# A change to a kernel

A Trainium2 kernel in raw Bass for eight cores. Each change is traced through the code before it is run; then its result is given, and at the end why.

## The reference

~~~python
import jax, jax.numpy as jnp
from jax import lax
import numpy as np
D_MODEL = 1024
BATCH = 32
SEQ = 2048
DEPTH = 2
HEAD_DIM = 64
N_Q_HEADS = 16
N_KV_HEADS = 4
GQA_GROUP = N_Q_HEADS // N_KV_HEADS
ATTN_WIDTH = N_Q_HEADS * HEAD_DIM
KV_WIDTH = N_KV_HEADS * HEAD_DIM
WINDOW = 128
BLOCK = WINDOW
CONV_WIDTH = D_MODEL
CONV_K = 3
D_FF = 4 * D_MODEL
RMS_EPS = 1e-6
NEG_INF = -1e30
IN_SPLIT_SIZES = (ATTN_WIDTH, KV_WIDTH, KV_WIDTH, CONV_WIDTH, CONV_WIDTH, CONV_WIDTH, D_MODEL, D_MODEL)
IN_COLS = sum(IN_SPLIT_SIZES)
kernel_name = "hybrid_swa_sink_alibi_shortconv_gated_block"
def rmsnorm(x, g):
    xf = x.astype(jnp.float32)
    y = xf * lax.rsqrt(jnp.mean(xf * xf, axis=-1, keepdims=True) + RMS_EPS)
    return (y * g.astype(jnp.float32)).astype(x.dtype)
def alibi_slopes():
    h = np.arange(1, N_Q_HEADS + 1, dtype=np.float32)
    return jnp.asarray(np.power(np.float32(2.0), -8.0 * h / N_Q_HEADS), dtype=jnp.float32)
def sliding_window_sink_attention(q, k, v, sinks):
    B, S = q.shape[0], q.shape[1]
    nblk = S // BLOCK
    qb = q.reshape(B, nblk, BLOCK, N_KV_HEADS, GQA_GROUP, HEAD_DIM)
    kb = k.reshape(B, nblk, BLOCK, N_KV_HEADS, HEAD_DIM)
    vb = v.reshape(B, nblk, BLOCK, N_KV_HEADS, HEAD_DIM)
    pad = ((0, 0), (1, 0), (0, 0), (0, 0), (0, 0))
    k_band = jnp.concatenate([jnp.pad(kb[:, :-1], pad), kb], axis=2)
    v_band = jnp.concatenate([jnp.pad(vb[:, :-1], pad), vb], axis=2)
    qb = jnp.moveaxis(qb, 1, 0)
    k_band = jnp.moveaxis(k_band, 1, 0)
    v_band = jnp.moveaxis(v_band, 1, 0)
    r = jnp.arange(BLOCK)[:, None]
    j = jnp.arange(2 * BLOCK)[None, :]
    dist = BLOCK + r - j
    in_window = (dist >= 0) & (dist < WINDOW)
    slopes = alibi_slopes().reshape(N_KV_HEADS, GQA_GROUP)
    bias = -slopes[:, :, None, None] * dist.astype(jnp.float32)[None, None]
    sink = sinks.astype(jnp.float32).reshape(1, N_KV_HEADS, GQA_GROUP, 1, 1)
    scale = HEAD_DIM ** -0.5
    def one_block(args):
        qi, ki, vi, i = args
        s = jnp.einsum('bqhgd,bkhd->bhgqk', qi, ki, preferred_element_type=jnp.float32) * scale + bias
        valid = in_window & ((i - 1) * BLOCK + j >= 0)
        s = jnp.where(valid, s, NEG_INF)
        m = jnp.maximum(jnp.max(s, axis=-1, keepdims=True), sink)
        p = jnp.exp(s - m)
        denom = jnp.sum(p, axis=-1, keepdims=True) + jnp.exp(sink - m)
        return jnp.einsum('bhgqk,bkhd->bqhgd', (p / denom).astype(vi.dtype), vi)
    out = lax.map(one_block, (qb, k_band, v_band, jnp.arange(nblk)))
    return jnp.moveaxis(out, 0, 1).reshape(B, S, ATTN_WIDTH)
def gated_short_conv(b_gate, c_gate, u, conv_w, conv_b):
    y = c_gate * u
    z = lax.conv_general_dilated(
        y, conv_w[:, None, :], window_strides=(1,), padding=[(CONV_K - 1, 0)],
        dimension_numbers=('NWC', 'WIO', 'NWC'), feature_group_count=CONV_WIDTH)
    return b_gate * (z + conv_b)
def setup_inputs(seed: int = 0) -> dict:
    key = jax.random.key(seed)
    ks = jax.random.split(key, 18)
    f32 = jnp.float32
    nrm = lambda k, shape, s: jax.random.normal(k, shape, f32) * s
    return {
        "x": nrm(ks[0], (BATCH, SEQ, D_MODEL), 1.0),
        "g_mix": 1.0 + nrm(ks[1], (DEPTH, D_MODEL), 0.02),
        "w_in": nrm(ks[2], (DEPTH, D_MODEL, IN_COLS), D_MODEL ** -0.5),
        "b_gates": nrm(ks[3], (DEPTH, 2 * D_MODEL), 0.02),
        "sinks": nrm(ks[4], (DEPTH, N_Q_HEADS), 1.0),
        "w_attn_out": nrm(ks[5], (DEPTH, ATTN_WIDTH, D_MODEL), ATTN_WIDTH ** -0.5),
        "conv_w": nrm(ks[6], (DEPTH, CONV_K, CONV_WIDTH), CONV_K ** -0.5),
        "conv_b": nrm(ks[7], (DEPTH, CONV_WIDTH), 0.02),
        "w_conv_out": nrm(ks[8], (DEPTH, CONV_WIDTH, D_MODEL), CONV_WIDTH ** -0.5),
        "w_o": nrm(ks[9], (DEPTH, D_MODEL, D_MODEL), D_MODEL ** -0.5),
        "g_mlp": 1.0 + nrm(ks[10], (DEPTH, D_MODEL), 0.02),
        "w_up": nrm(ks[11], (DEPTH, D_MODEL, D_FF), D_MODEL ** -0.5),
        "w_down": nrm(ks[12], (DEPTH, D_FF, D_MODEL), D_FF ** -0.5),
        "g_final": 1.0 + nrm(ks[13], (D_MODEL,), 0.02),
    }
def reference(x, g_mix, w_in, b_gates, sinks, w_attn_out, conv_w, conv_b, w_conv_out, w_o,
              g_mlp, w_up, w_down, g_final):
    B, S, _ = x.shape
    split_idx = list(np.cumsum(IN_SPLIT_SIZES)[:-1])
    for l in range(DEPTH):
        h = rmsnorm(x, g_mix[l])
        proj = jnp.einsum('bsd,dc->bsc', h, w_in[l])
        q, k, v, cb, cc, cu, ga, gc = jnp.split(proj, split_idx, axis=-1)
        q = q.reshape(B, S, N_Q_HEADS, HEAD_DIM)
        k = k.reshape(B, S, N_KV_HEADS, HEAD_DIM)
        v = v.reshape(B, S, N_KV_HEADS, HEAD_DIM)
        y_attn = jnp.einsum('bse,ed->bsd', sliding_window_sink_attention(q, k, v, sinks[l]), w_attn_out[l])
        y_conv = jnp.einsum('bse,ed->bsd', gated_short_conv(cb, cc, cu, conv_w[l], conv_b[l]), w_conv_out[l])
        gate_a = jax.nn.sigmoid(ga + b_gates[l, :D_MODEL])
        gate_c = jax.nn.sigmoid(gc + b_gates[l, D_MODEL:])
        merged = gate_a * y_attn + gate_c * y_conv
        x = x + jnp.einsum('bsd,de->bse', merged, w_o[l])
        h2 = rmsnorm(x, g_mlp[l])
        u = jnp.square(jax.nn.relu(jnp.einsum('bsd,df->bsf', h2, w_up[l])))
        x = x + jnp.einsum('bsf,fd->bsd', u, w_down[l])
    return rmsnorm(x, g_final)
~~~

## The kernel

This version passes the check below.

~~~python
import numpy as np
import ml_dtypes
import concourse.bass as bass
import concourse.mybir as mybir
from concourse.bass_utils import run_bass_kernel_spmd
F32 = mybir.dt.float32
BF16 = mybir.dt.bfloat16
AF = mybir.ActivationFunctionType
ALU = mybir.AluOpType
D = 1024
KC = 8
T = 512
NBLK = 4
L_FULL = 2
SEQ = 2048
N_CORES = 8
NQH = 16
HD = 64
EPS = 1e-6
NWSLOT = 5
NPSB = 8
SPASS = (1, 2, 0, 1, 2)
XP = 4
WP = 4
TDMA = 3
OQ, OK_, OV, OCB, OCC, OCU, OGA, OGC = 0, 1024, 1280, 1536, 2560, 3584, 4608, 5632
HE = [0, 1, 2, 3, 8, 9, 10, 11]
HO = [4, 5, 6, 7, 12, 13, 14, 15]
def _win_perm():
    cols = []
    for c in range(8):
        cols += list(range(OQ + HE[c] * 64, OQ + HE[c] * 64 + 64))
        cols += list(range(OQ + HO[c] * 64, OQ + HO[c] * 64 + 64))
    cols += list(range(OK_, OK_ + 256))
    cols += list(range(OV, OV + 256))
    for i in range(8):
        cols += list(range(OCC + 128 * i, OCC + 128 * i + 128))
        cols += list(range(OCU + 128 * i, OCU + 128 * i + 128))
        cols += list(range(OCB + 128 * i, OCB + 128 * i + 128))
        cols += list(range(OGC + 128 * i, OGC + 128 * i + 128))
    cols += list(range(OGA, OGA + 1024))
    return np.asarray(cols, dtype=np.int64)
MQ, MKV, MC, MGA = 0, 1024, 1536, 5632
def _tile_catalogue():
    t = [("win", 0, MQ, 512), ("win", 0, MQ + 512, 512), ("win", 0, MKV, 512)]
    t += [("win", 0, MC + 512 * i, 512) for i in range(8)]
    t += [("wco", 0, 512 * jg, 512) for jg in range(2)]
    for jg in range(2):
        t += [("win", 0, MGA + 512 * jg, 512), ("wao", 0, 512 * jg, 512)]
    t += [("wo", 0, 512 * og, 512) for og in range(2)]
    t += [("wup", 0, 512 * fg, 512) for fg in range(8)]
    t += [("wdn", 1024 * kq, 512 * og, 512) for og in range(2) for kq in range(4)]
    return t
T512 = _tile_catalogue()
TIDX = {k: i for i, k in enumerate(T512)}
class Prog:
    ENG = ["pe", "act", "dve", "pool", "sp"]
    def __init__(self):
        self.q = {e: [] for e in self.ENG}
        self.cnt = {}
        self.seen = {e: {} for e in self.ENG}
        self.lastw = {}
        self.readers = {}
    def op(self, eng, fn, reads=(), writes=(), inc=True, dma=None):
        deps = {}
        def add(t):
            if t is None:
                return
            s, v = t
            if v > deps.get(s, 0):
                deps[s] = v
        for r in reads:
            add(self.lastw.get(r))
        for w in writes:
            add(self.lastw.get(w))
            rd = self.readers.get(w)
            if rd:
                for s, v in rd.items():
                    add((s, v))
        waits = []
        seen = self.seen[eng]
        for s, v in deps.items():
            if s == "pe" and eng == "pe":
                continue
            if v > seen.get(s, 0):
                waits.append((s, v))
                seen[s] = v
        if dma is not None:
            self.cnt[dma] = self.cnt.get(dma, 0) + 16
            tok = (dma, self.cnt[dma])
            incspec = (dma, 16)
        elif inc:
            self.cnt[eng] = self.cnt.get(eng, 0) + 1
            tok = (eng, self.cnt[eng])
            incspec = (eng, 1)
        else:
            tok = (eng, self.cnt.get(eng, 0) + 1)
            incspec = None
        self.q[eng].append((waits, fn, incspec))
        for r in reads:
            rd = self.readers.setdefault(r, {})
            if tok[1] > rd.get(tok[0], 0):
                rd[tok[0]] = tok[1]
        for w in writes:
            self.lastw[w] = tok
            self.readers[w] = {}
        return tok
    def final_wait(self, eng, toks):
        waits = []
        for s, v in toks:
            if v > self.seen[eng].get(s, 0):
                waits.append((s, v))
                self.seen[eng][s] = v
        self.q[eng].append((waits, None, None))
    def sem_keys(self):
        return list(self.cnt.keys())
def build_program(ntiles, depth, tiles_per_seq=4, dbg=None):
    nc = bass.Bass("TRN2", target_bir_lowering=False)
    L = depth
    dt = nc.dram_tensor
    N512 = len(T512)
    x_d = dt("x", [ntiles, 128, KC * T], F32, kind="ExternalInput").ap()
    out_d = dt("out", [ntiles, 128, KC * T], F32, kind="ExternalOutput").ap()
    w512_d = dt("w512", [L, N512, 128, KC * 512], F32, kind="ExternalInput").ap()
    NPV = L * 64 + 8
    pvec_d = dt("pvec", [128, NPV], F32, kind="ExternalInput").ap()
    sink_d = dt("sinkb", [128, L * 16], F32, kind="ExternalInput").ap()
    etab_d = dt("etab", [128, 2 * 16 * 128], F32, kind="ExternalInput").ap()
    idb_d = dt("identb", [128, 128], BF16, kind="ExternalInput").ap()
    scr512 = dt("wscr512", [L, N512, 128, KC * 512], BF16, kind="Internal").ap()
    sb = nc.alloc_sbuf_tensor
    big = sb("big", [128, 32, T], BF16)
    xT = sb("xT", [128, 2, KC, T], F32)
    hb = sb("hb", [128, KC, T], BF16)
    mbuf = sb("mbuf", [128, KC, T], F32)
    kT = sb("kT", [128, L, 2, 5 * 128], BF16)
    Vt = sb("Vt", [128, L, 5, 4 * 65], BF16)
    etab = sb("etab_s", [128, 2, 16, 128], F32)
    PT = sb("PT", [128, 4, 1024], BF16)
    sexp = sb("sexp", [128, 4, T], F32)
    ccs = sb("ccs", [128, T], F32)
    yb = sb("yb", [128, 2, T + 2], F32)
    zb = sb("zb", [128, 2, T], F32)
    yh = sb("yh", [128, L, 8, 2], F32)
    attn_n = sb("attn_n", [128, 3, D], BF16)
    den = sb("den", [128, 2, 8], F32)
    rden = sb("rden", [128, 2, 8], F32)
    wk = sb("wk", [128, 5, T], F32)
    ssb = sb("ssb", [128, T], BF16)
    mse = sb("mse", [128, T], F32)
    rst = sb("rst", [128, 3, T], F32)
    wbuf = sb("wbuf", [128, NWSLOT, KC, 512], BF16)
    pvec = sb("pvec_s", [128, NPV], F32)
    hbias = sb("hbias", [128, L, 16], F32)
    sexpk = sb("sinkexp", [128, L * 16], F32)
    epsc = sb("epsc", [128, 1], F32)
    identb = sb("identb_s", [128, 128], BF16)
    ones = sb("ones", [128, 128], BF16)
    psf = nc.alloc_psum_tensor("psf", [128, NPSB, 512], F32)
    P = Prog()
    P.sbuf_left = nc.sbuf_bytes_remaining
    def col(name, l, c):
        base = {"g_mix": 0, "g_mlp": 8, "b_ga": 16, "b_gc": 24, "cw0": 32, "cw1": 40, "cw2": 48, "cb": 56}[name]
        o = l * 64 + base + c
        return pvec[:, o:o + 1]
    def gfin(c):
        o = L * 64 + c
        return pvec[:, o:o + 1]
    PV_, SK_, ET_, ID_, ON_, EP_, HBI_ = [("c", i) for i in range(7)]
    def emit_xload(t, pieces=XP, after=()):
        b = t % 2
        n = KC // pieces
        for p in range(pieces):
            P.op("sp", lambda e, t=t, b=b, p=p, n=n: e.dma_start(
                out=xT[:, b, p * n:(p + 1) * n, :].rearrange("q a n -> q (a n)"),
                in_=x_d[t, :, p * n * T:(p + 1) * n * T]),
                reads=after, writes=[("xT", b, p * n + i) for i in range(n)], dma=("xl", b, p))
    P.op("sp", lambda e: e.dma_start(out=pvec[:], in_=pvec_d), writes=[PV_], dma=("cst", 0))
    emit_xload(0, KC)
    X0 = [("xT", 0, KC - 1)]
    P.op("sp", lambda e: e.dma_start(out=sexpk[:], in_=sink_d), reads=X0, writes=[SK_], dma=("cst", 1))
    P.op("sp", lambda e: e.dma_start(out=identb[:], in_=idb_d), reads=X0, writes=[ID_], dma=("cst", 2))
    P.op("sp", lambda e: e.dma_start(out=etab[:].rearrange("p a h q -> p (a h q)"), in_=etab_d), reads=X0, writes=[ET_], dma=("cst", 3))
    P.q["sp"][-1][0].append((("w", 1), 16))
    P.op("dve", lambda e: e.memset(ones[:], 1.0), writes=[ON_])
    P.op("dve", lambda e: e.memset(epsc[:], EPS), writes=[EP_])
    P.op("dve", lambda e: e.memset(Vt[:], 1.0), writes=[("V", l, s) for l in range(L) for s in range(5)])
    for l in range(L):
        P.op("dve", lambda e, l=l: e.tensor_scalar(hbias[:, l, :], pvec[:, l * 64 + 16:l * 64 + 32], 0.5, None, ALU.mult),
             reads=[PV_], writes=[HBI_])
    wtiles = []
    sp_at = []
    cur = {"t": 0}
    def wget(kind, l, r0, c0, ncol):
        i = len(wtiles)
        slot = i % NWSLOT
        res = ("w", slot)
        rd = dict(P.readers.get(res, {}))
        wtiles.append(((kind, l, r0, c0, ncol), slot, rd, cur["t"]))
        fill = i // NWSLOT + 1
        P.lastw[res] = (res, 16 * fill)
        P.readers[res] = {}
        P.cnt[res] = 16 * fill
        if i == 0:
            for p in range(WP - 1):
                P.lastw[("wf", p)] = (("wf", p), 16)
                P.cnt[("wf", p)] = 16
        sp_at.append(len(P.q["sp"]))
        return slot
    def emit_weight_dmas():
        seen = P.seen["pool"]
        q = P.q["pool"]
        st_cnt = {}
        stored = {}
        stores = []
        def need(s, v, waits):
            if v > seen.get(s, 0):
                waits.append((s, v))
                seen[s] = v
        nth = {}
        for i, ((kind, l, r0, c0, ncol), slot, rd, t_) in enumerate(wtiles):
            idx = TIDX[(kind, r0, c0, ncol)]
            scr = scr512[l, idx]
            srcf = w512_d[l, idx]
            key = (l, idx)
            if key not in nth:
                nth[key] = len(nth)
            fill = i // NWSLOT + 1
            waits = []
            for s, v in rd.items():
                need(s, v, waits)
            if i in (1, 2):
                need(("xl", 0, KC // 2 * i - 1), 16, waits)
            if st_cnt.get(slot, 0):
                need(("ws", slot), st_cnt[slot], waits)
            dst = wbuf[:, slot, :, 0:ncol]
            if key in stored:
                need(stored[key][0], stored[key][1], waits)
                s_ = scr.rearrange("p (kc n) -> p kc n", kc=KC)
            else:
                s_ = srcf.rearrange("p (kc n) -> p kc n", kc=KC)
            np_ = WP if i == 0 else 1
            n_ = KC // np_
            for p in range(np_):
                q.append((waits if p == 0 else [], (lambda e, dst=dst, s_=s_, p=p, n_=n_: e.dma_start(
                    out=dst[:, p * n_:(p + 1) * n_, :], in_=s_[:, p * n_:(p + 1) * n_, :])),
                    (("w", slot) if p == np_ - 1 else ("wf", p), 16)))
            if key not in stored and t_ == (1 if nth[key] < 10 else SPASS[nth[key] % len(SPASS)]):
                st_cnt[slot] = st_cnt.get(slot, 0) + 16
                P.cnt[("ws", slot)] = st_cnt[slot]
                stored[key] = (("ws", slot), st_cnt[slot])
                d_ = scr.rearrange("p (kc n) -> p kc n", kc=KC)
                stores.append((sp_at[max(i - 1, 0)], ([(("w", slot), 16 * fill)], (lambda e, dst=dst, d_=d_: e.dma_start(
                    out=d_, in_=dst)), (("ws", slot), 16))))
        for at, item in reversed(stores):
            P.q["sp"].insert(at, item)
    psstate = {"n": 0, "ring": list(range(NPSB))}
    def psget():
        r = psstate["ring"]
        b = r[psstate["n"] % len(r)]
        psstate["n"] += 1
        return b
    rr = {}
    def ring(name, n):
        v = rr.get(name, 0)
        rr[name] = v + 1
        return v % n
    def mm(b, lhsT, rhs, start, stop, reads, inc):
        P.op("pe", lambda e: e.matmul(psf[:, b, :], lhsT, rhs, start=start, stop=stop),
             reads=reads, writes=[("ps", b)], inc=inc)
    def mm_group(b, slot, c0, src):
        for kc in range(KC):
            ap, res = src(kc)
            mm(b, wbuf[:, slot, kc, c0:c0 + 128], ap, kc == 0, kc == KC - 1, [("w", slot), res], kc == KC - 1)
    def mm_outer(bs, slot, src):
        for kc in range(KC):
            ap, res = src(kc)
            p = kc * WP // KC
            wres = ("wf", p) if len(wtiles) == 1 and p < WP - 1 else ("w", slot)
            for c, b in enumerate(bs):
                mm(b, wbuf[:, slot, kc, c * 128:(c + 1) * 128], ap, kc == 0, kc == KC - 1,
                   [wres, res], kc == KC - 1)
    def bigc(i):
        return big[:, i, :]
    H0, Q0, CV0, AT0 = 0, 8, 16, 24
    def s_hb(kc):
        return hb[:, kc, :], ("hb", kc)
    def s_h0(kc):
        return bigc(H0 + kc), ("big", H0 + kc)
    def s_cv(kc):
        return bigc(CV0 + kc), ("big", CV0 + kc)
    def s_at(kc):
        return bigc(AT0 + kc), ("big", AT0 + kc)
    def stat_chunk(xb, kc):
        acc = sexp[:, 0, :]
        if kc == 0:
            P.op("act", lambda e: e.activation(acc, xT[:, xb, kc, :], AF.Square),
                 reads=[("xT", xb, kc)], writes=[("sx", 0)])
            return
        s = 1 + ring("sq", 3)
        P.op("act", lambda e: e.activation(sexp[:, s, :], xT[:, xb, kc, :], AF.Square),
             reads=[("xT", xb, kc)], writes=[("sx", s)])
        if kc == KC - 1:
            P.op("dve", lambda e: e.tensor_tensor(ssb[:], acc, sexp[:, s, :], ALU.add),
                 reads=[("sx", 0), ("sx", s)], writes=[("ssb",)])
        else:
            P.op("dve", lambda e: e.tensor_tensor(acc, acc, sexp[:, s, :], ALU.add),
                 reads=[("sx", 0), ("sx", s)], writes=[("sx", 0)])
    def stat_mm():
        b = psget()
        mm(b, ones[:], ssb[:], True, True, [ON_, ("ssb",)], True)
        return b
    def stat_fin(b, r, power):
        P.op("act", lambda e: e.activation(mse[:], psf[:, b, :], AF.Ln, bias=epsc[:, 0:1], scale=1.0 / D),
             reads=[("ps", b), EP_], writes=[("mse",)])
        P.op("act", lambda e: e.activation(rst[:, r, :], mse[:], AF.Exp, scale=power),
             reads=[("mse",)], writes=[("rst", r)])
    R1, R2, RF = 0, 1, 2
    def norm_chunk(dst, dres, xb, kc, g, r):
        P.op("dve", lambda e: e.scalar_tensor_tensor(dst, xT[:, xb, kc, :], g, rst[:, r, :], ALU.mult, ALU.mult),
             reads=[("xT", xb, kc), ("rst", r), PV_], writes=[dres])
    def h_ahead(xb, kc):
        norm_chunk(hb[:, kc, :], ("hb", kc), xb, kc, col("g_mix", 0, kc), R1)
    def emit_final(t, pieces):
        xb = t % 2
        for kc in range(KC):
            norm_chunk(xT[:, xb, kc, :], ("xT", xb, kc), xb, kc, gfin(kc), RF)
            if (kc + 1) % (KC // pieces) == 0:
                n = KC // pieces
                k0 = kc + 1 - n
                P.op("sp", lambda e, k0=k0, n=n: e.dma_start(
                    out=out_d[t, :, k0 * T:(k0 + n) * T],
                    in_=xT[:, xb, k0:k0 + n, :].rearrange("q a n -> q (a n)")),
                    reads=[("xT", xb, k0 + i) for i in range(n)], dma=("xo", xb, kc))
    fin = []
    for kc in range(KC):
        P.op("dve", lambda e, kc=kc: e.tensor_scalar(hb[:, kc, :], xT[:, 0, kc, :], col("g_mix", 0, kc), None, ALU.mult),
             reads=[("xT", 0, kc), PV_], writes=[("hb", kc)])
        stat_chunk(0, kc)
    def emit_layer(t, l):
        xb = t % 2
        first = (t % tiles_per_seq == 0)
        last_of_seq = (t % tiles_per_seq == tiles_per_seq - 1)
        late = l > 0 or t == 0
        s_h = s_h0 if late else s_hb
        psstate["ring"] = list(range(NPSB))
        def q_evict(b, c):
            if not late:
                P.op("act", lambda e: e.activation(bigc(Q0 + c), psf[:, b, :], AF.Copy, scale=0.125),
                     reads=[("ps", b)], writes=[("big", Q0 + c)])
            else:
                P.op("dve", lambda e: e.scalar_tensor_tensor(bigc(Q0 + c), psf[:, b, :], 0.125, rst[:, R1, :], ALU.mult, ALU.mult),
                     reads=[("ps", b), ("rst", R1)], writes=[("big", Q0 + c)])
        def h_mix(kc):
            norm_chunk(bigc(H0 + kc), ("big", H0 + kc), xb, kc, col("g_mix", l, kc), R1)
        slot = wget("win", l, 0, MQ, 512)
        bs = [psget() for _ in range(4)]
        mm_outer(bs, slot, s_hb)
        if late:
            stat_fin(stat_mm(), R1, -0.5)
            h_mix(0)
            h_mix(1)
        for c in range(4):
            q_evict(bs[c], c)
        if late:
            for kc in range(2, KC):
                h_mix(kc)
        slot = wget("win", l, 0, MQ + 512, 512)
        for c in range(4):
            b = psget()
            mm_group(b, slot, c * 128, s_hb)
            if fin and c == 0:
                stat_fin(stat_mm(), RF, -0.5)
            q_evict(b, 4 + c)
        slot = wget("win", l, 0, MKV, 512)
        for cc_ in range(2):
            b = psget()
            mm_group(b, slot, cc_ * 128, s_hb)
            if late:
                P.op("dve", lambda e, b=b, cc_=cc_: e.tensor_tensor(kT[:, l, cc_, 128:640], psf[:, b, :], rst[:, R1, :], ALU.mult),
                     reads=[("ps", b), ("rst", R1)], writes=[("kT", l, 1 + s_) for s_ in range(4)])
            else:
                P.op("act", lambda e, b=b, cc_=cc_: e.activation(kT[:, l, cc_, 128:640], psf[:, b, :], AF.Copy),
                     reads=[("ps", b)], writes=[("kT", l, 1 + s_) for s_ in range(4)])
        for blk in range(NBLK):
            b = psget()
            for kc in range(KC):
                ap, res = s_h(kc)
                P.op("pe", lambda e, b=b, slot=slot, kc=kc, blk=blk, ap=ap: e.matmul(
                    psf[:, b, 0:256], ap[:, blk * 128:(blk + 1) * 128], wbuf[:, slot, kc, 256:512],
                    start=(kc == 0), stop=(kc == KC - 1)),
                    reads=[("w", slot), res], writes=[("ps", b)], inc=(kc == KC - 1))
            P.op("act", lambda e, b=b, blk=blk: e.activation(
                Vt[:, l, 1 + blk, :].rearrange("p (g d) -> p g d", g=4)[:, :, 0:64],
                psf[:, b, 0:256].rearrange("p (g d) -> p g d", g=4), AF.Copy),
                reads=[("ps", b)], writes=[("V", l, 1 + blk)])
        if fin:
            emit_final(fin.pop(0), XP)
        if t == 0 and l == 0:
            P.op("act", lambda e: e.activation(sexpk[:], sexpk[:], AF.Exp), reads=[SK_], writes=[SK_])
        emit_mix(t, l, s_h, first, last_of_seq)
        psstate["ring"] = list(range(NPSB))
        gq = []
        def ga(j, sg):
            bg = psget()
            mm_group(bg, sg, (j % 4) * 128, s_h)
            gs = ring("gate", 3)
            P.op("act", lambda e: e.activation(wk[:, gs, :], psf[:, bg, :], AF.Tanh, bias=hbias[:, l, j:j + 1], scale=0.5),
                 reads=[("ps", bg), HBI_], writes=[("wk", gs)])
            gq.append(gs)
        def ya(j, sw):
            by = psget()
            mm_group(by, sw, (j % 4) * 128, s_at)
            gs = gq.pop(0)
            ts = 3 + ring("tmpb", 2)
            P.op("dve", lambda e: e.scalar_tensor_tensor(wk[:, ts, :], wk[:, gs, :], 1.0, psf[:, by, :], ALU.add, ALU.mult),
                 reads=[("ps", by), ("wk", gs)], writes=[("wk", ts)])
            P.op("dve", lambda e: e.tensor_tensor(bigc(CV0 + j), wk[:, ts, :], mbuf[:, j, :], ALU.add),
                 reads=[("wk", ts), ("m", j)], writes=[("big", CV0 + j)])
        sgs, sws = {}, {}
        seq = [("g", 0), ("g", 1), ("g", 2)]
        for j in range(8):
            seq.append(("y", j))
            if j + 3 < 8:
                seq.append(("g", j + 3))
        for kind, j in seq:
            if kind == "g":
                if j // 4 not in sgs:
                    sgs[j // 4] = wget("win", l, 0, MGA + 512 * (j // 4), 512)
                ga(j, sgs[j // 4])
            else:
                if j // 4 not in sws:
                    sws[j // 4] = wget("wao", l, 0, 512 * (j // 4), 512)
                ya(j, sws[j // 4])
        def wo_evict(b, j):
            P.op("dve", lambda e: e.scalar_tensor_tensor(xT[:, xb, j, :], psf[:, b, :], 0.5, xT[:, xb, j, :], ALU.mult, ALU.add),
                 reads=[("ps", b), ("xT", xb, j)], writes=[("xT", xb, j)])
            P.op("act", lambda e: e.activation(hb[:, j, :], xT[:, xb, j, :], AF.Copy, scale=col("g_mlp", l, j)),
                 reads=[("xT", xb, j), PV_], writes=[("hb", j)])
        slot = wget("wo", l, 0, 0, 512)
        bs = [psget() for _ in range(4)]
        mm_outer(bs, slot, s_cv)
        for j in range(4):
            wo_evict(bs[j], j)
        slot = wget("wo", l, 0, 512, 512)
        for j in range(4, 8):
            b = psget()
            mm_group(b, slot, (j - 4) * 128, s_cv)
            wo_evict(b, j)
            stat_chunk(xb, j - 4)
        def up_evict(b, f):
            rs = ring("relu", 3)
            P.op("act", lambda e: e.activation(wk[:, rs, :], psf[:, b, :], AF.Relu),
                 reads=[("ps", b)], writes=[("wk", rs)])
            P.op("dve", lambda e: e.tensor_tensor(bigc(f), wk[:, rs, :], wk[:, rs, :], ALU.mult),
                 reads=[("wk", rs)], writes=[("big", f)])
        for fg in range(8):
            slot = wget("wup", l, 0, 512 * fg, 512)
            if fg == 0:
                bs = [psget() for _ in range(4)]
                mm_outer(bs, slot, s_hb)
                for ff in range(4):
                    up_evict(bs[ff], ff)
                continue
            for ff in range(4):
                b = psget()
                mm_group(b, slot, ff * 128, s_hb)
                up_evict(b, 4 * fg + ff)
                if fg == 1:
                    stat_chunk(xb, 4 + ff)
            if fg == 2:
                stat_fin(stat_mm(), R2, -1.0)
        ahead = l == L - 1 and t + 1 < ntiles
        if ahead:
            nxb = (t + 1) % 2
        for og in range(2):
            bs = [psget() for _ in range(4)]
            for kq in range(4):
                slot = wget("wdn", l, 1024 * kq, 512 * og, 512)
                for jj in range(4):
                    for kc in range(KC):
                        f = kq * 8 + kc
                        mm(bs[jj], wbuf[:, slot, kc, jj * 128:(jj + 1) * 128], bigc(f), f == 0, f == 31,
                           [("w", slot), ("big", f)], kc == KC - 1)
                if og == 0 and ahead:
                    if kq == 0:
                        for kc in range(KC):
                            stat_chunk(nxb, kc)
                    if kq == 1:
                        stat_fin(stat_mm(), R1, -0.5)
            if og == 0 and ahead:
                for kc in range(KC):
                    h_ahead(nxb, kc)
            for jj in range(4):
                j = 4 * og + jj
                ts = 3 + ring("tmpb", 2)
                P.op("dve", lambda e, b=bs[jj], ts=ts: e.tensor_tensor(wk[:, ts, :], psf[:, b, :], rst[:, R2, :], ALU.mult),
                     reads=[("ps", bs[jj]), ("rst", R2)], writes=[("wk", ts)])
                P.op("dve", lambda e, ts=ts, j=j: e.tensor_tensor(xT[:, xb, j, :], wk[:, ts, :], xT[:, xb, j, :], ALU.add),
                     reads=[("wk", ts), ("xT", xb, j)], writes=[("xT", xb, j)])
                if l + 1 < L:
                    P.op("act", lambda e, j=j: e.activation(hb[:, j, :], xT[:, xb, j, :], AF.Copy, scale=col("g_mix", l + 1, j)),
                         reads=[("xT", xb, j), PV_], writes=[("hb", j)])
            for j in range(4 * og, 4 * og + 4):
                stat_chunk(xb, j)
    def emit_mix(t, l, s_h, first, last_of_seq):
        psstate["ring"] = [4, 5, 6, 7]
        fill = []
        cv = {"prev": None}
        def emit_cb():
            slot_, i_, s_ = cv["prev"]
            bcb = psget()
            mm_group(bcb, slot_, 256, s_h)
            P.op("dve", lambda e: e.tensor_tensor(bigc(CV0 + i_), psf[:, bcb, :], zb[:, s_, :], ALU.mult),
                 reads=[("ps", bcb), ("z", s_)], writes=[("big", CV0 + i_)])
        cslot = {}
        def conv_c(i):
            cslot[i] = wget("win", l, 0, MC + 512 * i, 512)
            bcc = psget()
            mm_group(bcc, cslot[i], 0, s_h)
            P.op("act", lambda e: e.activation(ccs[:], psf[:, bcc, :], AF.Copy),
                 reads=[("ps", bcc)], writes=[("ccs",)])
        def conv_u(i):
            bcu = psget()
            mm_group(bcu, cslot[i], 128, s_h)
            s = ring("conv", 2)
            if first:
                P.op("dve", lambda e: e.memset(yb[:, s, 0:2], 0.0), writes=[("ybh", s)])
            else:
                P.op("dve", lambda e: e.tensor_copy(yb[:, s, 0:2], yh[:, l, i, :]),
                     reads=[("yh", l, i)], writes=[("ybh", s)])
            P.op("dve", lambda e: e.tensor_tensor(yb[:, s, 2:T + 2], psf[:, bcu, :], ccs[:], ALU.mult),
                 reads=[("ps", bcu), ("ccs",)], writes=[("yb", s)])
            P.op("act", lambda e: e.activation(zb[:, s, :], yb[:, s, 2:T + 2], AF.Identity, bias=col("cb", l, i), scale=col("cw2", l, i)),
                 reads=[("yb", s), PV_], writes=[("z", s)])
            P.op("dve", lambda e: e.scalar_tensor_tensor(zb[:, s, :], yb[:, s, 1:T + 1], col("cw1", l, i), zb[:, s, :], ALU.mult, ALU.add),
                 reads=[("yb", s), ("ybh", s), ("z", s)], writes=[("z", s)])
            P.op("dve", lambda e: e.scalar_tensor_tensor(zb[:, s, :], yb[:, s, 0:T], col("cw0", l, i), zb[:, s, :], ALU.mult, ALU.add),
                 reads=[("yb", s), ("ybh", s), ("z", s)], writes=[("z", s)])
            if not last_of_seq:
                P.op("dve", lambda e: e.tensor_copy(yh[:, l, i, :], yb[:, s, T:T + 2]),
                     reads=[("yb", s)], writes=[("yh", l, i)])
            cv["prev"] = (cslot[i], i, s)
        def gc(j):
            bg = psget()
            mm_group(bg, cslot[j], 384, s_h)
            P.op("act", lambda e: e.activation(mbuf[:, j, :], psf[:, bg, :], AF.Tanh, bias=hbias[:, l, 8 + j:9 + j], scale=0.5),
                 reads=[("ps", bg), HBI_], writes=[("m", j)])
        sws = {}
        def yc(j):
            if j // 4 not in sws:
                sws[j // 4] = wget("wco", l, 0, 512 * (j // 4), 512)
            by = psget()
            mm_group(by, sws[j // 4], (j % 4) * 128, s_cv)
            P.op("dve", lambda e: e.scalar_tensor_tensor(mbuf[:, j, :], mbuf[:, j, :], 1.0, psf[:, by, :], ALU.add, ALU.mult),
                 reads=[("ps", by), ("m", j)], writes=[("m", j)])
        for i in range(8):
            fill.append(lambda i=i: conv_c(i))
            if i > 0:
                fill.append(emit_cb)
            fill.append(lambda i=i: conv_u(i))
            if i < 6:
                fill.append(lambda i=i: gc(i))
        fill.append(emit_cb)
        fill.append(lambda: gc(6))
        fill.append(lambda: gc(7))
        for j in range(8):
            fill.append(lambda j=j: yc(j))
        def F(n):
            for _ in range(n):
                if fill:
                    fill.pop(0)()
        def emit_scores(blk, gp, st):
            kbs = [1] if (first and blk == 0) else [0, 1]
            for kb in kbs:
                slot_k = blk + kb
                for p in range(2):
                    b = 2 * kb + p
                    P.op("pe", lambda e, p=p, b=b, slot_k=slot_k: e.matmul(
                        psf[:, b, :].rearrange("p (a q) -> p a q", a=4),
                        kT[p * 64:(p + 1) * 64, l, gp, slot_k * 128:(slot_k + 1) * 128],
                        big[p * 64:(p + 1) * 64, Q0 + 4 * gp:Q0 + 4 * gp + 4, blk * 128:(blk + 1) * 128],
                        start=True, stop=True),
                        reads=[("kT", l, slot_k)] + [("big", Q0 + 4 * gp + a) for a in range(4)],
                        writes=[("ps", b)], inc=True)
            for kb in kbs:
                sx = [("sx", 2 * kb), ("sx", 2 * kb + 1)]
                P.op("act", lambda e, kb=kb: e.activation(sexp[:, 2 * kb:2 * kb + 2, :], psf[:, 2 * kb:2 * kb + 2, :], AF.Exp),
                     reads=[("ps", 2 * kb), ("ps", 2 * kb + 1)], writes=sx)
                P.op("dve", lambda e, kb=kb: e.tensor_tensor(
                    PT[:, 2 * st + kb, :],
                    sexp[:, 2 * kb:2 * kb + 2, :].rearrange("p a n -> p (a n)"),
                    etab[:, kb, 8 * gp:8 * gp + 8, :].rearrange("p a n -> p (a n)"), ALU.mult),
                    reads=sx + [ET_], writes=[("PT", 2 * st + kb)])
            return blk, gp, st, kbs
        by_dma = t >= TDMA
        ablk = [ring("an", 3) for _ in range(NBLK)]
        def emit_pv(unit):
            blk, gp, st, kbs = unit
            an = ablk[blk]
            for p in range(2):
                g = 2 * gp + p
                for a in range(4):
                    for ki, kb in enumerate(kbs):
                        P.op("pe", lambda e, a=a, kb=kb, ki=ki, p=p, g=g: e.matmul(
                            psf[:, p, a * 65:(a + 1) * 65], PT[:, 2 * st + kb, p * 512 + a * 128:p * 512 + (a + 1) * 128],
                            Vt[:, l, blk + kb, g * 65:(g + 1) * 65], start=(ki == 0), stop=(ki == len(kbs) - 1)),
                            reads=[("PT", 2 * st + kb), ("V", l, blk + kb)], writes=[("ps", p)],
                            inc=(a == 3 and ki == len(kbs) - 1))
            ds = ring("den", 2)
            pv = psf[:, 0:2, 0:260].rearrange("p b (a d) -> p b a d", a=4)
            bk = [("ps", 0), ("ps", 1)]
            P.op("dve", lambda e: e.tensor_tensor(
                den[:, ds, :].rearrange("p (b a) -> p b a", b=2), pv[:, :, :, 64],
                sexpk[:, l * 16 + 8 * gp:l * 16 + 8 * gp + 8].rearrange("p (b a) -> p b a", b=2), ALU.add),
                reads=bk + [SK_], writes=[("den", ds)])
            P.op("dve", lambda e: e.reciprocal(rden[:, ds, :], den[:, ds, :]),
                 reads=[("den", ds)], writes=[("rden", ds)])
            P.op("dve", lambda e: e.tensor_tensor(
                attn_n[:, an, gp * 512:(gp + 1) * 512].rearrange("p (b a d) -> p b a d", b=2, a=4),
                pv[:, :, :, 0:64],
                rden[:, ds, :].rearrange("p (b a) -> p b a", b=2).unsqueeze(3).broadcast_to([128, 2, 4, 64]), ALU.mult),
                reads=bk + [("rden", ds)], writes=[("attn_n", an, 2 * gp), ("attn_n", an, 2 * gp + 1)])
        def emit_tr(blk):
            an = ablk[blk]
            if by_dma:
                P.op("sp", lambda e: e.dma_start_transpose(
                    out=big[:, AT0:AT0 + 8, blk * 128:(blk + 1) * 128], in_=attn_n[:, an, :]),
                    reads=[("attn_n", an, g) for g in range(4)], writes=[("big", AT0 + j) for j in range(8)], dma=("tr", blk))
                return
            b = 2
            pst = psf[:, b, :].bitcast(BF16)
            for j in range(8):
                P.op("pe", lambda e, j=j: e.transpose(pst[:, j * 128:(j + 1) * 128], attn_n[:, an, j * 128:(j + 1) * 128], identb[:]),
                     reads=[("attn_n", an, j // 2), ID_], writes=[("ps", b)], inc=(j == 7))
            P.op("act", lambda e: e.activation(
                big[:, AT0:AT0 + 8, blk * 128:(blk + 1) * 128], pst.rearrange("p (a q) -> p a q", a=8), AF.Copy),
                reads=[("ps", b)], writes=[("big", AT0 + j) for j in range(8)])
        units = [(blk, gp) for blk in range(NBLK) for gp in range(2)]
        pend = None
        tr = []
        for n, (blk, gp) in enumerate(units):
            u = emit_scores(blk, gp, n % 2)
            F(1 if by_dma and n > 3 else 2)
            if tr:
                emit_tr(tr.pop(0))
            if pend is not None:
                emit_pv(pend)
                if pend[1] == 1 and by_dma:
                    emit_tr(pend[0])
                elif pend[1] == 1:
                    tr.append(pend[0])
            F(3 if by_dma or n < 7 else 1)
            pend = u
        emit_pv(pend)
        if by_dma:
            emit_tr(pend[0])
        while fill:
            F(1)
        if not by_dma:
            emit_tr(pend[0])
        if not last_of_seq:
            P.op("dve", lambda e: e.tensor_copy(kT[:, l, :, 0:128], kT[:, l, :, 512:640]),
                 reads=[("kT", l, 4)], writes=[("kT", l, 0)])
            P.op("dve", lambda e: e.tensor_copy(Vt[:, l, 0, :], Vt[:, l, 4, :]),
                 reads=[("V", l, 4)], writes=[("V", l, 0)])
    for t in range(ntiles):
        cur["t"] = t
        for l in range(L):
            emit_layer(t, l)
            if l == 0 and t + 1 < ntiles:
                emit_xload(t + 1, after=[("big", H0)] if t == 0 else ())
        fin.append(t)
    psstate["ring"] = list(range(NPSB))
    stat_fin(stat_mm(), RF, -0.5)
    emit_final(fin.pop(0), KC)
    emit_weight_dmas()
    P.final_wait("sp", [(k, v) for k, v in P.cnt.items() if isinstance(k, tuple) and k[0] == "xo"])
    sems = {}
    for k in P.sem_keys():
        nm = "s_" + ("_".join(str(z) for z in k) if isinstance(k, tuple) else str(k))
        sems[k] = nc.alloc_semaphore(nm)
    def runner(name):
        def body(e):
            for waits, fn, inc in P.q[name]:
                for s, v in waits:
                    e.wait_ge(sems[s], v)
                if fn is None:
                    continue
                ins = fn(e)
                if inc is not None:
                    ins.then_inc(sems[inc[0]], inc[1])
        return body
    with nc.Block() as block:
        block.tensor(runner("pe"))
        block.scalar(runner("act"))
        block.vector(runner("dve"))
        block.gpsimd(runner("pool"))
        block.sync(runner("sp"))
    return nc, P
def host_consts(depth):
    slopes = np.power(np.float32(2.0), -8.0 * np.arange(1, NQH + 1, dtype=np.float32) / NQH).astype(np.float32)
    j = np.arange(128)[:, None]
    r = np.arange(128)[None, :]
    et = np.zeros((128, 2, NQH, 128), dtype=np.float32)
    for h in range(NQH):
        dprev = (128 + r - j).astype(np.float32)
        dcur = (r - j).astype(np.float32)
        et[:, 0, h, :] = np.where(j > r, np.exp(-slopes[h] * np.maximum(dprev, 0.0)), 0.0)
        et[:, 1, h, :] = np.where(j <= r, np.exp(-slopes[h] * np.maximum(dcur, 0.0)), 0.0)
    identb = np.eye(128, dtype=np.float32).astype(ml_dtypes.bfloat16)
    return et.reshape(128, -1), identb
def prep_weights(inputs, depth):
    L = depth
    perm = _win_perm()
    ws = {
        "win": np.asarray(inputs["w_in"], dtype=np.float32)[:L][:, :, perm],
        "wao": np.asarray(inputs["w_attn_out"], dtype=np.float32),
        "wco": np.asarray(inputs["w_conv_out"], dtype=np.float32),
        "wo": np.asarray(inputs["w_o"], dtype=np.float32),
        "wup": np.asarray(inputs["w_up"], dtype=np.float32),
        "wdn": np.asarray(inputs["w_down"], dtype=np.float32),
    }
    def tiled(tiles):
        out = np.empty((L, len(tiles), 128, KC * tiles[0][3]), dtype=np.float32)
        for l in range(L):
            for i, (kind, r0, c0, n) in enumerate(tiles):
                blk = ws[kind][l, r0:r0 + 1024, c0:c0 + n]
                out[l, i] = blk.reshape(KC, 128, n).transpose(1, 0, 2).reshape(128, KC * n)
        return out
    def cols(v):
        return np.asarray(v, dtype=np.float32).reshape(8, 128).T
    pv = np.zeros((128, L * 64 + 8), dtype=np.float32)
    for l in range(L):
        o = l * 64
        pv[:, o + 0:o + 8] = cols(inputs["g_mix"][l])
        pv[:, o + 8:o + 16] = cols(inputs["g_mlp"][l])
        pv[:, o + 16:o + 24] = cols(np.asarray(inputs["b_gates"])[l, :D])
        pv[:, o + 24:o + 32] = cols(np.asarray(inputs["b_gates"])[l, D:])
        pv[:, o + 32:o + 40] = cols(np.asarray(inputs["conv_w"])[l, 0])
        pv[:, o + 40:o + 48] = cols(np.asarray(inputs["conv_w"])[l, 1])
        pv[:, o + 48:o + 56] = cols(np.asarray(inputs["conv_w"])[l, 2])
        pv[:, o + 56:o + 64] = cols(inputs["conv_b"][l])
    pv[:, L * 64:L * 64 + 8] = cols(inputs["g_final"])
    sinkb = np.ascontiguousarray(np.broadcast_to(np.asarray(inputs["sinks"], dtype=np.float32)[:L].reshape(1, L * 16), (128, L * 16)))
    et, identb = host_consts(L)
    shared = {
        "w512": tiled(T512),
        "pvec": pv, "sinkb": sinkb, "etab": et, "identb": identb,
    }
    return shared
_CACHE = {}
def run(inputs, depth=L_FULL, seq=SEQ, dbg=None):
    x = np.asarray(inputs["x"], dtype=np.float32)
    B, S, _ = x.shape
    assert S == seq and B % N_CORES == 0
    bpc = B // N_CORES
    tiles_per_seq = S // T
    ntiles = bpc * tiles_per_seq
    key = (ntiles, depth, tiles_per_seq, dbg)
    if key not in _CACHE:
        _CACHE[key] = build_program(ntiles, depth, tiles_per_seq, dbg)[0]
    nc = _CACHE[key]
    shared = prep_weights(inputs, depth)
    in_maps = []
    for c in range(N_CORES):
        m = dict(shared)
        xc = x[c * bpc:(c + 1) * bpc].reshape(ntiles, T, KC, 128)
        m["x"] = np.ascontiguousarray(xc.transpose(0, 3, 2, 1)).reshape(ntiles, 128, KC * T)
        in_maps.append(m)
    res = run_bass_kernel_spmd(nc, in_maps, core_ids=list(range(N_CORES)))
    outs = [np.asarray(r["out"], dtype=np.float32).reshape(ntiles, 128, KC, T).transpose(0, 3, 2, 1).reshape(bpc, S, D)
            for r in res.results]
    return np.concatenate(outs, axis=0)
def kernel(**inputs):
    return run(inputs)
~~~

## The check

Each version is built for the chip and then run in the instruction-level simulator with its race detector on. The run must end, and the outputs must be finite and agree with the reference within bounds. A version can fail by a data race, a semaphore race, a deadlock, NaN or inf, wrong values, a read of memory that it has not written, or a refusal by the build. The simulator fills memory that was never written with NaN and refuses most reads of bytes that still belong to an earlier tile.

## Change 1, to the kernel above

~~~diff
--- before.py
+++ after.py
@@ -19,7 +19,7 @@
 EPS = 1e-6
 NWSLOT = 5
 NPSB = 8
-SPASS = (1, 2, 0, 1, 2)
+SPASS = (1, 2, 3, 2, 0, 3, 2, 1, 3, 2)
 XP = 4
 WP = 4
 TDMA = 3
@@ -125,7 +125,7 @@
     NPV = L * 64 + 8
     pvec_d = dt("pvec", [128, NPV], F32, kind="ExternalInput").ap()
     sink_d = dt("sinkb", [128, L * 16], F32, kind="ExternalInput").ap()
-    etab_d = dt("etab", [128, 2 * 16 * 128], F32, kind="ExternalInput").ap()
+    dist_d = dt("dist", [128, 2 * 128], F32, kind="ExternalInput").ap()
     idb_d = dt("identb", [128, 128], BF16, kind="ExternalInput").ap()
     scr512 = dt("wscr512", [L, N512, 128, KC * 512], BF16, kind="Internal").ap()
     sb = nc.alloc_sbuf_tensor
@@ -180,8 +180,7 @@
     X0 = [("xT", 0, KC - 1)]
     P.op("sp", lambda e: e.dma_start(out=sexpk[:], in_=sink_d), reads=X0, writes=[SK_], dma=("cst", 1))
     P.op("sp", lambda e: e.dma_start(out=identb[:], in_=idb_d), reads=X0, writes=[ID_], dma=("cst", 2))
-    P.op("sp", lambda e: e.dma_start(out=etab[:].rearrange("p a h q -> p (a h q)"), in_=etab_d), reads=X0, writes=[ET_], dma=("cst", 3))
-    P.q["sp"][-1][0].append((("w", 1), 16))
+    P.op("sp", lambda e: e.dma_start(out=ccs[:, 0:256], in_=dist_d), reads=X0, writes=[("ccs",)], dma=("cst", 3))
     P.op("dve", lambda e: e.memset(ones[:], 1.0), writes=[ON_])
     P.op("dve", lambda e: e.memset(epsc[:], EPS), writes=[EP_])
     P.op("dve", lambda e: e.memset(Vt[:], 1.0), writes=[("V", l, s) for l in range(L) for s in range(5)])
@@ -358,6 +357,11 @@
         mm_outer(bs, slot, s_hb)
         if late:
             stat_fin(stat_mm(), R1, -0.5)
+        if t == 0 and l == 0:
+            for h in range(NQH):
+                P.op("act", lambda e, h=h: e.activation(etab[:, :, h, :], ccs[:, 0:256].rearrange("p (b r) -> p b r", b=2), AF.Exp,
+                                                        scale=-(2.0 ** (-8.0 * (h + 1) / NQH))),
+                     reads=[("ccs",)], writes=[ET_])
             h_mix(0)
             h_mix(1)
         for c in range(4):
@@ -699,17 +703,11 @@
         block.sync(runner("sp"))
     return nc, P
 def host_consts(depth):
-    slopes = np.power(np.float32(2.0), -8.0 * np.arange(1, NQH + 1, dtype=np.float32) / NQH).astype(np.float32)
     j = np.arange(128)[:, None]
     r = np.arange(128)[None, :]
-    et = np.zeros((128, 2, NQH, 128), dtype=np.float32)
-    for h in range(NQH):
-        dprev = (128 + r - j).astype(np.float32)
-        dcur = (r - j).astype(np.float32)
-        et[:, 0, h, :] = np.where(j > r, np.exp(-slopes[h] * np.maximum(dprev, 0.0)), 0.0)
-        et[:, 1, h, :] = np.where(j <= r, np.exp(-slopes[h] * np.maximum(dcur, 0.0)), 0.0)
+    d = np.concatenate([np.where(j > r, 128 + r - j, 30000), np.where(j <= r, r - j, 30000)], axis=1).astype(np.float32)
     identb = np.eye(128, dtype=np.float32).astype(ml_dtypes.bfloat16)
-    return et.reshape(128, -1), identb
+    return d, identb
 def prep_weights(inputs, depth):
     L = depth
     perm = _win_perm()
@@ -743,10 +741,10 @@
         pv[:, o + 56:o + 64] = cols(inputs["conv_b"][l])
     pv[:, L * 64:L * 64 + 8] = cols(inputs["g_final"])
     sinkb = np.ascontiguousarray(np.broadcast_to(np.asarray(inputs["sinks"], dtype=np.float32)[:L].reshape(1, L * 16), (128, L * 16)))
-    et, identb = host_consts(L)
+    d, identb = host_consts(L)
     shared = {
         "w512": tiled(T512),
-        "pvec": pv, "sinkb": sinkb, "etab": et, "identb": identb,
+        "pvec": pv, "sinkb": sinkb, "dist": d, "identb": identb,
     }
     return shared
 _CACHE = {}
~~~

### Trace

1. Hunks in order.
   - `SPASS` grows from 5 to 10 entries and now contains 3. It touches `stores`, the sp queue, and `("ws", slot)`.
   - The DRAM input `etab` (4096 columns) becomes `dist` (256 columns).
   - The sp load of `etab_s` becomes a load into `ccs[:, 0:256]` on `("cst", 3)`, under the name `("ccs",)`. The extra wait on `("w", 1)` goes with the old load.
   - In `emit_layer`, 16 act Exp ops fill `etab[:, :, h, :]`. They sit under a new `if t == 0 and l == 0:` placed between `stat_fin(...)` and `h_mix(0)`.
   - `host_consts` and `prep_weights` return and pass the distance table.

2. SPASS, ordering of scratch. The condition is `t_ == (1 if nth[key] < 10 else SPASS[nth[key] % len(SPASS)])`. Key 10 takes SPASS[0]=1, key 12 takes 3, and key 14 takes 0. With 16 tiles per core, t=3 exists. Until a key is stored, its loads come from `w512_d`; afterwards the load carries `need(stored[key][0], stored[key][1], waits)`. For key 12 the load at t=4 therefore waits for the store of t=3. The next fill of the slot waits for `("ws", slot)`, so one slot never has two stores in flight, and `("w", slot)` cannot pass 16*fill under the store's wait. This closes.

3. SPASS, can sp deadlock? At t=3 `by_dma` is true (TDMA=3), so stores now share the sp queue with `dma_start_transpose`. A store for fill i sits at `sp_at[i-1]` and waits for fill i, which needs the PE reads of tile i-5 and any earlier store of that slot.
   - The danger is a PE op emitted before `wget(i)` that depends on an sp item emitted after `wget(i-1)`.
   - The readers of the transposed chunks are the `ya` calls, which come after the wgets for MGA and wao, while all four transposes are emitted inside `emit_mix`.
   - The other dependence is the `attn_n` ring of 3. Block 3 overwrites block 0's slot at n=7, while block 0's transpose is emitted at n=2. Fills popped by then are 12 and 33, and the `conv_c` calls at indices 15, 19, 23 and 26 lie between. The dependent op is several wgets later, so no cycle forms.
   - `emit_xload` and the final stores are likewise consumed many wgets later.
   The Trainium skill's page on DMA says a transpose next to ordinary DMAs needs nothing, and both are on one issuing queue. This closes.

4. Load into `ccs`. `ccs` is [128, 512] F32 and `dist_d` is [128, 256], so the shapes agree. The token is ("cst", 3) at 16, and the only earlier wait is X0's last chunk. The removed wait on ("w", 1) only delayed the large table behind weight fill 1; nothing else was ordered by it. Weight fills 1 and 2 wait on ("xl", 0, 3) and ("xl", 0, 7), which still exist. This closes.

5. New act ops. Each reads `("ccs",)`, so the first waits for ("cst", 3) at 16. The output is [128, 2, 128] with a step of 2048 elements between the halves; the input view is [128, 2, 128] over 256 contiguous elements. Both are F32 SBUF, the scale is a Python float, and Exp is an ACTIVATE function. Each writes `ET_`, so each waits on act's previous count; those increments come from completed predecessors, so they end. The DVE product in `emit_scores` reads `ET_` and waits for the sixteenth. `conv_c(0)` then writes `ccs` and picks up the act readers recorded in `P.readers`. The order is held by semaphores.

6. Values of the table. Masked entries are 30000. The smallest slope is 2^-8, giving exp(-117.2), far below the fp32 range of normals, so effectively 0. The largest slope gives exp(-21213), again 0. Unmasked entries give exp(-slope*dist) as before, with the same layout: the halves are index 0 (previous block) and 1 (current block). This closes as correct.

7. The place of insertion. The earlier code was one block:
   `if late:` / `stat_fin(stat_mm(), R1, -0.5)` / `h_mix(0)` / `h_mix(1)`.
   The added `if t == 0 and l == 0:` stands at 8 spaces and its `for` at 12. The unchanged lines `h_mix(0)` and `h_mix(1)` also stand at 12. Which block owns them now? Python attaches them to the nearest open block at that indent, the new `if`. They follow the `for` body as statements of `if t == 0 and l == 0:`, no longer of `if late:`.

8. Runs by hand.
   - t=0, l=0: the new condition holds, so the 16 exps, then `h_mix(0)` and `h_mix(1)`, then chunks 2..7 through `for kc in range(2, KC)`. All eight chunks are written.
   - t=0, l=1: `late` is true and the new condition is false. `stat_fin` runs, chunks 0 and 1 are skipped, and 2..7 are written.
   - t=1, l=0: `late` is false, and `s_h` is `s_hb`, which `h_ahead` filled. Nothing is lost.
   - t=1, l=1 up to t=15, l=1: same as t=0, l=1; chunks 0 and 1 are skipped each time.

9. Who then writes `big[:, 0, :]` and `big[:, 1, :]` before layer 1 reads them? `s_h = s_h0` returns `bigc(H0 + kc)` with H0=0. The last writers are `up_evict` for f=0 and f=1 of layer 0, `bigc(f)` = relu squared. Layer 1's V matmuls, `conv_c`, `conv_u`, `emit_cb`, `gc` and `ga` all contract over kc=0..7 with these two stale chunks, 256 of 1024 input features. Q and K use `s_hb` and stay right.

10. Is this a race or a never-written read instead? The tracker's `lastw` for ("big", 0) is the layer 0 DVE write, and PE waits for it; layer 0's `wdn` reads are on PE itself. The bytes are initialised, and they belong to a fixed tensor, so the read is legal. Are the values finite? They are squares of modest activations; the scores are untouched, and tanh and the final rmsnorm bound the rest. So the result is finite but wrong.

11. Weighing. The stores at t=3, the `ccs` reuse and the table itself hold. The captured `h_mix(0)` and `h_mix(1)` lines are certain on every schedule and corrupt V, the convolution and both gates of layer 1 for every token. With a quarter of the features replaced by unrelated nonnegative values, the outputs should fall well outside any sensible bound. The forecast is a run that ends cleanly with wrong values.

Verdict before the run: it gives wrong values (chance of passing: 3 in 100).

### Result

The version gave wrong values.

~~~text
output 0 (32, 2048, 1024): relative error 5.475e-01 (under 2e-2 is asked for); farthest at (22, 479, 925): 1.2664140462875366 for -2.510692596435547
~~~

## Trying a fix

Step 7 of the trace found this fault, and steps 8 and 9 follow it: `h_mix(0)` and `h_mix(1)` fell under `if t == 0 and l == 0:`, so layer 1 reads stale chunks 0 and 1. That accounts for relative error 5.475e-01 against 2e-2 in finite output 0.

~~~diff
--- before.py
+++ after.py
@@ -363,4 +363,5 @@
                                                         scale=-(2.0 ** (-8.0 * (h + 1) / NQH))),
                      reads=[("ccs",)], writes=[ET_])
+        if late:
             h_mix(0)
             h_mix(1)
~~~

With `if late:` reopened above them, both calls run for layer 1 of every tile and for layer 0 of tile 0, after `stat_fin` wrote `rst[:, R1, :]`. The exps keep their place and order. Wrong values may have hidden nothing else, since the failed run reported no race or deadlock. The remaining risk is the longer `SPASS`, with stores at t=3 beside transposes on sp; that queue is unchanged by the patch and already ran to the end. Chance of passing: 93 in 100.

The patched version passed the check.

The pass confirms that the regrouping was the only fault the check met in the change as a whole. `if late:` again owns `h_mix(0)` and `h_mix(1)`, which cures the fault and gives up nothing: the longer `SPASS`, the distance table and the sixteen exps stay, though no run tested those hunks alone. By the code, moving the table block below the `q_evict` loop would also do. The patched version was not run on a chip.

## Why change 1 failed

The rule is Python's own: indentation decides which `if` owns a line, and an unchanged line can pass to a newly inserted `if` above it. Before the change, both calls shared one `if late:` block with `stat_fin`, so they ran wherever `s_h` was `s_h0`. A chip would be harmed too, since the emitted instruction streams lack the two writes (not run).

The trace in hindsight. The trace's forecast was right. Step 7 decided it by asking which block owns the unmoved lines, and steps 8 and 9 carried that to layer 1.

Step 4 overstates: the removed wait "only delayed the large table", and "nothing else was ordered by it". It sat on the in-order sp queue, so every later sp entry was held behind it too; those carry their own waits, so the closure stands. Step 5 is loose too: "each waits on act's previous count" holds for the second to the sixteenth exp only. The first finds no earlier writer or reader of `ET_` and waits for ("cst", 3) alone, which changes nothing in the outcome.

The patched version's pass settles, for the simulator only, the doubts about `SPASS`, the `ccs` reuse and the distance table.

To carry over. When a change inserts an `if` in the middle of an indented block, check which condition now owns the unchanged lines below it. Then run the later trips where the two conditions differ, and find who last wrote the buffers those lines used to fill.
